# Stage K of the RWKV layer: spreading the per-chunk A products over the PE array, with a new chunk order in the `abd` scratch and in the readers of `Yb`

A Trainium2 kernel in Tile, reviewed for correctness before it was run.

## The reference

~~~python
import jax
import jax.numpy as jnp
from jax import lax
import numpy as np
D_MODEL = 2048
BATCH = 1
SEQ = 256
DEPTH = 2
N_A_LAYERS = DEPTH // 2
N_B_LAYERS = DEPTH - N_A_LAYERS
NORM_EPS = 1e-6
RWKV_HEAD_SIZE = 64
RWKV_HEADS = D_MODEL // RWKV_HEAD_SIZE
DECAY_LORA = 96
AAA_LORA = 96
MV_LORA = 64
GN_EPS = 64e-5
NSA_HEADS = 16
NSA_GROUPS = 4
NSA_REP = NSA_HEADS // NSA_GROUPS
NSA_HEAD_DIM = D_MODEL // NSA_HEADS
NSA_WIDTH = NSA_HEADS * NSA_HEAD_DIM
KV_WIDTH = NSA_GROUPS * NSA_HEAD_DIM
N_BRANCH = 3
CMP_BLOCK = 32
CMP_STRIDE = 16
CMP_HIDDEN = 256
SEL_BLOCK = 64
SEL_TOP_N = 16
WINDOW = 512
Q_BLOCK = 64
ROPE_DIM = NSA_HEAD_DIM // 4
ROPE_THETA = 500000.0
NEG_INF = -1e30
FORCE_BONUS = 1e4
kernel_name = 'hybrid_rwkv7_nsa_yoco'
def rmsnorm(x, g):
    xf = x.astype(jnp.float32)
    y = xf * lax.rsqrt(jnp.mean(xf * xf, axis=-1, keepdims=True) + NORM_EPS)
    return (y * g.astype(jnp.float32)).astype(x.dtype)
def rope_partial(x, pos):
    half = ROPE_DIM // 2
    inv = ROPE_THETA ** (-jnp.arange(half, dtype=jnp.float32) / half)
    ang = pos.astype(jnp.float32)[:, None] * inv[None, :]
    cos = jnp.cos(ang)[None, :, None, :]
    sin = jnp.sin(ang)[None, :, None, :]
    xr = x[..., :ROPE_DIM].astype(jnp.float32)
    x1, x2 = xr[..., :half], xr[..., half:]
    rot = jnp.concatenate([x1 * cos - x2 * sin, x2 * cos + x1 * sin], axis=-1)
    return jnp.concatenate([rot.astype(x.dtype), x[..., ROPE_DIM:]], axis=-1)
def token_shift(x):
    return jnp.pad(x, ((0, 0), (1, 0), (0, 0)))[:, :-1]
def wkv7_scan(r, w, k, v, a, b):
    B, T, H, N = r.shape
    seq = tuple(jnp.moveaxis(t.astype(jnp.float32), 1, 0) for t in (r, w, k, v, a, b))
    def step(S, inp):
        r_t, w_t, k_t, v_t, a_t, b_t = inp
        sa = jnp.einsum('bhvk,bhk->bhv', S, a_t)
        S = S * w_t[:, :, None, :] + sa[..., None] * b_t[:, :, None, :] + v_t[..., None] * k_t[:, :, None, :]
        return S, jnp.einsum('bhvk,bhk->bhv', S, r_t)
    S0 = jnp.zeros((B, H, N, N), jnp.float32)
    _, o = lax.scan(step, S0, seq)
    return jnp.moveaxis(o, 0, 1)
def rwkv7_mixer(u, v_first, mu, w_rkvz, w0, w1, w2, a0, a1, a2, vres, k_k, k_a, r_k, ln_g, ln_b, w_o):
    B, T, D = u.shape
    xx = token_shift(u) - u
    mixed = u[None] + xx[None] * mu[:, None, None, :]
    rkvz = jnp.einsum('nbtd,nde->nbte', mixed[:4], w_rkvz)
    r, k, v, z = rkvz[0], rkvz[1], rkvz[2], rkvz[3]
    xv, xw, xa = mixed[2], mixed[4], mixed[5]
    w_log = -jax.nn.softplus(-(w0 + jnp.tanh(xw @ w1) @ w2)) - 0.5
    decay = jnp.exp(-jnp.exp(w_log.astype(jnp.float32)))
    a = jax.nn.sigmoid(a0 + (xa @ a1) @ a2)
    if vres is not None:
        v0, v1, v2 = vres
        v = v + (v_first - v) * jax.nn.sigmoid(v0 + (xv @ v1) @ v2)
    heads = lambda t: t.reshape(B, T, RWKV_HEADS, RWKV_HEAD_SIZE)
    kk = heads(k * k_k).astype(jnp.float32)
    kk = kk / jnp.maximum(jnp.sqrt(jnp.sum(kk * kk, axis=-1, keepdims=True)), 1e-12)
    k = k * (1.0 + (a - 1.0) * k_a)
    rh, kh, vh, ah = heads(r), heads(k), heads(v), heads(a)
    o = wkv7_scan(rh, heads(decay), kh, vh, -kk, kk * ah.astype(jnp.float32))
    mean = jnp.mean(o, axis=-1, keepdims=True)
    var = jnp.mean(jnp.square(o - mean), axis=-1, keepdims=True)
    o = ((o - mean) * lax.rsqrt(var + GN_EPS)).reshape(B, T, D) * ln_g + ln_b
    bonus = jnp.sum((rh * kh * r_k).astype(jnp.float32), axis=-1, keepdims=True) * vh
    o = (o + bonus.reshape(B, T, D)) * jax.nn.silu(z)
    return o.astype(u.dtype) @ w_o, v
def nsa_shared_kv(h, kv_norm_g, kv_w, cmp_pe, cmp_w1, cmp_w2):
    B, T, D = h.shape
    hn = rmsnorm(h, kv_norm_g)
    kv = (hn @ kv_w).reshape(B, T, 6, NSA_GROUPS, NSA_HEAD_DIM)
    k_c, v_c, k_s, v_s, k_w, v_w = [kv[:, :, i] for i in range(6)]
    pos = jnp.arange(T)
    k_s = rope_partial(k_s, pos)
    k_w = rope_partial(k_w, pos)
    n_cmp = (T - CMP_BLOCK) // CMP_STRIDE + 1
    idx = jnp.arange(n_cmp)[:, None] * CMP_STRIDE + jnp.arange(CMP_BLOCK)[None, :]
    def compress(t, j):
        blocks = t[:, idx] + cmp_pe[j][None, None, :, None, :]
        blocks = jnp.moveaxis(blocks, 3, 2).reshape(B, n_cmp, NSA_GROUPS, CMP_BLOCK * NSA_HEAD_DIM)
        return jax.nn.silu(blocks @ cmp_w1[j]) @ cmp_w2[j]
    k_cmp = rope_partial(compress(k_c, 0), idx[:, -1])
    v_cmp = compress(v_c, 1)
    to_g = lambda t: jnp.moveaxis(t, 2, 1)
    n_blk = T // SEL_BLOCK
    k_sel = to_g(k_s).reshape(B, NSA_GROUPS, n_blk, SEL_BLOCK, NSA_HEAD_DIM)
    v_sel = to_g(v_s).reshape(B, NSA_GROUPS, n_blk, SEL_BLOCK, NSA_HEAD_DIM)
    pad = ((0, 0), (0, 0), (WINDOW, 0), (0, 0))
    k_win = jnp.pad(to_g(k_w), pad)
    v_win = jnp.pad(to_g(v_w), pad)
    return (to_g(k_cmp), to_g(v_cmp), k_sel, v_sel, k_win, v_win)
def nsa_mixer(u, shared, w_in, gate_b, w_o):
    B, T, D = u.shape
    H, G, R, d = NSA_HEADS, NSA_GROUPS, NSA_REP, NSA_HEAD_DIM
    k_cmp, v_cmp, k_sel, v_sel, k_win, v_win = shared
    proj = u @ w_in
    q = rope_partial(proj[..., :NSA_WIDTH].reshape(B, T, H, d), jnp.arange(T))
    gl = proj[..., NSA_WIDTH:NSA_WIDTH + N_BRANCH * H] + gate_b
    z = proj[..., NSA_WIDTH + N_BRANCH * H:]
    gates = jax.nn.sigmoid(gl.astype(jnp.float32)).reshape(B, T, G, R, N_BRANCH)
    nq = T // Q_BLOCK
    q_blocks = q.reshape(B, nq, Q_BLOCK, G, R, d).transpose(1, 0, 3, 4, 2, 5)
    g_blocks = gates.reshape(B, nq, Q_BLOCK, G, R, N_BRANCH).transpose(1, 0, 3, 4, 2, 5)
    n_cmp = k_cmp.shape[2]
    n_blk = k_sel.shape[2]
    n_sel = min(SEL_TOP_N, n_blk)
    cmp_start = jnp.arange(n_cmp) * CMP_STRIDE
    cmp_end = cmp_start + CMP_BLOCK - 1
    cpos = cmp_start[:, None] + jnp.arange(CMP_BLOCK)[None, :]
    overlap = jax.nn.one_hot(cpos // SEL_BLOCK, n_blk, dtype=jnp.float32).mean(axis=1)
    blk = jnp.arange(n_blk)
    scale = d ** -0.5
    b_ix = jnp.arange(B)[:, None, None, None]
    g_ix = jnp.arange(G)[None, :, None, None]
    def block_fn(args):
        qb, gb, start = args
        tq = start + jnp.arange(Q_BLOCK)
        s = jnp.einsum('bgrqd,bgcd->bgrqc', qb, k_cmp).astype(jnp.float32) * scale
        vis = cmp_end[None, :] <= tq[:, None]
        p_cmp = jax.nn.softmax(jnp.where(vis, s, NEG_INF), axis=-1) * jnp.any(vis, axis=-1)[:, None]
        o_cmp = jnp.einsum('bgrqc,bgcd->bgrqd', p_cmp.astype(v_cmp.dtype), v_cmp)
        imp = jnp.einsum('bgrqc,cj->bgqj', p_cmp, overlap)
        cur = tq // SEL_BLOCK
        forced = (blk[None, :] == 0) | (blk[None, :] == cur[:, None]) | (blk[None, :] == cur[:, None] - 1)
        future = blk[None, :] > cur[:, None]
        imp = jnp.where(forced, FORCE_BONUS, jnp.where(future, NEG_INF, imp))
        _, sel = lax.top_k(imp, n_sel)
        ks = k_sel[b_ix, g_ix, sel]
        vs = v_sel[b_ix, g_ix, sel]
        s = jnp.einsum('bgrqd,bgqsld->bgrqsl', qb, ks).astype(jnp.float32) * scale
        kpos = sel[..., None] * SEL_BLOCK + jnp.arange(SEL_BLOCK)
        ok = kpos <= tq[None, None, :, None, None]
        s = jnp.where(ok[:, :, None], s, NEG_INF)
        p = jax.nn.softmax(s.reshape(B, G, R, Q_BLOCK, n_sel * SEL_BLOCK), axis=-1).reshape(s.shape)
        o_sel = jnp.einsum('bgrqsl,bgqsld->bgrqd', p.astype(vs.dtype), vs)
        kw = lax.dynamic_slice_in_dim(k_win, start, WINDOW + Q_BLOCK, axis=2)
        vw = lax.dynamic_slice_in_dim(v_win, start, WINDOW + Q_BLOCK, axis=2)
        wpos = start - WINDOW + jnp.arange(WINDOW + Q_BLOCK)
        diff = tq[:, None] - wpos[None, :]
        okw = (diff >= 0) & (diff < WINDOW) & (wpos[None, :] >= 0)
        s = jnp.einsum('bgrqd,bgkd->bgrqk', qb, kw).astype(jnp.float32) * scale
        p = jax.nn.softmax(jnp.where(okw, s, NEG_INF), axis=-1)
        o_win = jnp.einsum('bgrqk,bgkd->bgrqd', p.astype(vw.dtype), vw)
        o = gb[..., 0:1] * o_cmp + gb[..., 1:2] * o_sel + gb[..., 2:3] * o_win
        return o.astype(qb.dtype)
    starts = jnp.arange(nq) * Q_BLOCK
    o = lax.map(block_fn, (q_blocks, g_blocks, starts))
    o = o.transpose(1, 0, 4, 2, 3, 5).reshape(B, T, NSA_WIDTH)
    o = o * jax.nn.silu(z)
    return o @ w_o
def setup_inputs(seed: int = 0) -> dict:
    key = jax.random.key(seed)
    ks = jax.random.split(key, 32)
    D = D_MODEL
    na, nb = N_A_LAYERS, N_B_LAYERS
    nv = max(na - 1, 0)
    nrm = lambda i, shape, s: jax.random.normal(ks[i], shape, jnp.float32) * s
    return {
        'x': nrm(0, (BATCH, SEQ, D), 1.0),
        'a_norm_g': 1.0 + nrm(1, (na, D), 0.02),
        'a_mu': jax.random.uniform(ks[2], (na, 6, D), jnp.float32),
        'a_w_rkvz': nrm(3, (na, 4, D, D), D ** -0.5),
        'a_w0': jax.random.uniform(ks[4], (na, D), jnp.float32, minval=-6.0, maxval=0.0),
        'a_w1': nrm(5, (na, D, DECAY_LORA), D ** -0.5),
        'a_w2': nrm(6, (na, DECAY_LORA, D), 0.1 * DECAY_LORA ** -0.5),
        'a_a0': nrm(7, (na, D), 0.1),
        'a_a1': nrm(8, (na, D, AAA_LORA), D ** -0.5),
        'a_a2': nrm(9, (na, AAA_LORA, D), 0.1 * AAA_LORA ** -0.5),
        'a_v0': nrm(10, (nv, D), 0.1),
        'a_v1': nrm(11, (nv, D, MV_LORA), D ** -0.5),
        'a_v2': nrm(12, (nv, MV_LORA, D), 0.1 * MV_LORA ** -0.5),
        'a_k_k': 0.85 + nrm(13, (na, D), 0.02),
        'a_k_a': 1.0 + nrm(14, (na, D), 0.02),
        'a_r_k': nrm(15, (na, RWKV_HEADS, RWKV_HEAD_SIZE), 0.1),
        'a_ln_g': 1.0 + nrm(16, (na, D), 0.02),
        'a_ln_b': nrm(17, (na, D), 0.02),
        'a_w_o': nrm(18, (na, D, D), D ** -0.5),
        'kv_norm_g': 1.0 + nrm(19, (D,), 0.02),
        'kv_w': nrm(20, (D, 6 * KV_WIDTH), D ** -0.5),
        'cmp_pe': nrm(21, (2, CMP_BLOCK, NSA_HEAD_DIM), 0.1),
        'cmp_w1': nrm(22, (2, CMP_BLOCK * NSA_HEAD_DIM, CMP_HIDDEN), (CMP_BLOCK * NSA_HEAD_DIM) ** -0.5),
        'cmp_w2': nrm(23, (2, CMP_HIDDEN, NSA_HEAD_DIM), CMP_HIDDEN ** -0.5),
        'b_norm_g': 1.0 + nrm(24, (nb, D), 0.02),
        'b_w_in': nrm(25, (nb, D, 2 * NSA_WIDTH + N_BRANCH * NSA_HEADS), D ** -0.5),
        'b_gate_b': nrm(26, (nb, N_BRANCH * NSA_HEADS), 0.1),
        'b_w_o': nrm(27, (nb, NSA_WIDTH, D), NSA_WIDTH ** -0.5),
        'final_g': 1.0 + nrm(28, (D,), 0.02),
    }
def reference(x, a_norm_g, a_mu, a_w_rkvz, a_w0, a_w1, a_w2, a_a0, a_a1, a_a2, a_v0, a_v1, a_v2,
              a_k_k, a_k_a, a_r_k, a_ln_g, a_ln_b, a_w_o, kv_norm_g, kv_w, cmp_pe, cmp_w1, cmp_w2,
              b_norm_g, b_w_in, b_gate_b, b_w_o, final_g):
    h = x
    v_first = None
    shared = None
    for layer in range(DEPTH):
        if layer < N_A_LAYERS:
            i = layer
            vres = None if i == 0 else (a_v0[i - 1], a_v1[i - 1], a_v2[i - 1])
            y, v = rwkv7_mixer(rmsnorm(h, a_norm_g[i]), v_first, a_mu[i], a_w_rkvz[i],
                               a_w0[i], a_w1[i], a_w2[i], a_a0[i], a_a1[i], a_a2[i], vres,
                               a_k_k[i], a_k_a[i], a_r_k[i], a_ln_g[i], a_ln_b[i], a_w_o[i])
            if i == 0:
                v_first = v
            h = h + y
        else:
            if shared is None:
                shared = nsa_shared_kv(h, kv_norm_g, kv_w, cmp_pe, cmp_w1, cmp_w2)
            j = layer - N_A_LAYERS
            h = h + nsa_mixer(rmsnorm(h, b_norm_g[j]), shared, b_w_in[j], b_gate_b[j], b_w_o[j])
    return rmsnorm(h, final_g)
_drawn_inputs = setup_inputs
def setup_inputs(seed=0):
    import zlib
    import numpy as np
    out = dict(_drawn_inputs(seed))
    spreads = {}
    factors = {'a_norm_g': 2.949,
     'a_w1': 8.0,
     'a_w2': 8.0,
     'a_a0': 2.905,
     'a_a1': 3.117,
     'a_a2': 3.094,
     'a_k_k': 8.0,
     'a_k_a': 5.961,
     'a_ln_g': 6.762,
     'a_ln_b': 6.572,
     'kv_norm_g': 8.0,
     'cmp_pe': 3.892,
     'b_norm_g': 8.0,
     'b_gate_b': 8.0,
     'final_g': 2.738}
    for name, (base, spread) in spreads.items():
        noise = np.random.default_rng([zlib.crc32(name.encode()), seed]).standard_normal(out[name].shape)
        drawn = base * np.exp(spread * noise) if base else spread * noise
        out[name] = jnp.asarray(drawn.astype(out[name].dtype))
    for name, factor in factors.items():
        out[name] = (out[name] * factor).astype(out[name].dtype)
    return out
~~~

## The kernel before

This version passed the check below.

Parts that the change does not touch are left out, as marked.

~~~python
import math
from contextlib import ExitStack
import numpy as np
import concourse.bass as bass
import concourse.tile as tile
from concourse import mybir
from concourse._compat import with_exitstack
F32 = mybir.dt.float32
F32R = mybir.dt.float32r
AF = mybir.ActivationFunctionType
OP = mybir.AluOpType
AX = mybir.AxisListType
PSUM = bass.MemoryType.PSUM
T, D, NK = 256, 2048, 16
LORA = 96
CH = 64
NCH = T // CH
DECAY = math.exp(-0.5)
NEG = -1e30
NCMP = 15
GRP = 4
HEADS = 16
HID = 256
SCALE = 128 ** -0.5
def _layout():
# ... lines 26 to 32 left out
    f["rst"] = np.tile((np.arange(T) % CH != 0)[None], (128, 1))
# ... lines 34 to 56 left out
COLS, BLOB = _layout()
RAWB, AHEAD, SPLB = 5, 3, 2
HS, HSK = 300, 4
W1D, CXG = 5, 1
KPO = 3
KLAG = 2
AUX = {2: ("B0",), 3: ("G",), 4: ("B1",), 5: ("Y",), 7: ("A0",), 8: ("A1",), 9: ("T",)}
AUXL = {2: ("B0",), 3: ("G",), 4: ("B1",), 5: ("Y",), 8: ("T",), 9: ("A0",), 10: ("A1",)}
OPEN = (32, "G", "B0", "B1", 3, "Y", 3, "A0", 2, "A1", 8)
FILL = (3, 3, 3, 2, 3, 2, 3, 3, 2, 2, 3, 3)
FILLL = (3, 3, 3, 2, 3, 2, 3, 3, 3, 3, 3, 3)
FILLO, LASTFILL = 4, 28
ZHOOK = (2, 4)
QZ = (0, 25, 24, 1, 2, 23, 22, 21, 3, 20, 19, 18, 4, 17, 16, 15, 14, 13, 12, 11, 10)
SQG, XPG, W2G = 0, 1, 0
ZB = 8
KS, KD = 3, 3
WARM, PRE, KM, MEN = (17, 3, 1, 4), 4, 4, "vsgp"
QTB, QB, PB, TB, OGB, RPB = 1, 8, 3, 3, 1, 1
OLG, VLG = 1, 0
TAILB = 0
OTG = 0
RPG = 0
THB = 0
APOOL = 3
PRI = dict(chPE=0, chE=100, srPE=0, srE=0, skPE=0, skE=0, stE=0, atPE=1000, atE=0, cpPE=0, w=0, mx=0)
DV, DW, DK, DZ, DT, DL, DRM = 2000.0, 1000.0, 1400.0, 1200.0, 1000.0, 8000.0, 3000.0
# ... lines 84 to 123 left out
class Weights:
    def __init__(self, tc, pool, raw_bufs, ahead):
# ... lines 126 to 131 left out
        self.due, self.hold = [], False
    def add(self, ap, per, queue=True):
        n, cols = ap.shape[1:]
        self.pieces.append((ap, per))
# ... lines 136 to 145 left out
    def load(self, n):
        while self.loaded < min(n, len(self.loads)):
# ... lines 148 to 150 left out
            t = self.pool.tile([128, 1024], F32, name="wraw", bufs=self.raw_bufs)
# ... lines 152 to 173 left out
    def high(self):
# ... lines 175 to 179 left out
        hv, lv = [pool.tile([128, 512], F32R, name=nm, bufs=bufs)[:, :per * cols]
# ... lines 181 to 193 left out
def hybrid_kernel(ctx: ExitStack, tc: tile.TileContext, a: dict, out: bass.AP):
    nc = tc.nc
    V, S, G, PE = nc.vector, nc.scalar, nc.gpsimd, nc.tensor
# ... lines 197 to 208 left out
    consts = ctx.enter_context(tc.tile_pool(name="consts", bufs=1))
    wpool = ctx.enter_context(tc.tile_pool(name="wpool", bufs=1))
    dram = ctx.enter_context(tc.tile_pool(name="dram", bufs=1, space=bass.MemoryType.DRAM))
# ... lines 212 to 216 left out
    def open_psum(tiles):
        pool = tc.alloc_tile_pool(name="psum", bufs=1, space=PSUM, reuse_waits="tile")
        for kind, n in tiles:
            pool.tile([128, 512 if kind == "bank" else 1024], F32, name=f"{kind}{n}", bufs=1)
        return pool
    psum = open_psum([("bank", n) for n in range(8)])
    pair_tile = lambda n: psum.tile([128, 1024], F32, name=f"pair{n}", bufs=1)
    def accp(name="acc"):
# ... lines 225 to 227 left out
        return psum.tile([128, 512], F32, name=f"bank{b[n % len(b)]}", bufs=1)
    banks(acc=(0, 1, 2, 3, 4, 5), tp=(6, 7), lora=(7,), warm=(0,), pp=(5,))
    vd = dram.tile([NK, 128, T], F32, name="vd")
    zd = dram.tile([NK, 128, T], F32, name="zd")
    def store_heads(d, nb, tt, t, eng):
        for i in range(2):
            dst = bass.AP(tensor=d.tensor, offset=d.offset + 4 * nb * 128 * T + (2 * tt + i) * CH,
                          ap=[[T, 64], [64 * T, 8], [1, 64]])
            eng.dma_start(dst, t[64 * i:64 * i + 64, :].rearrange("p (n d) -> p n d", d=64))
    W = Weights(tc, wpool, RAWB, AHEAD)
    win = a["b_w_in"][0]
    wr, wk, wv, wz = [a["a_w_rkvz"][0, i] for i in range(4)]
    def by_rows(w, k0, nk, c0, cols):
        return w[k0 * 128:(k0 + nk) * 128, c0:c0 + cols].rearrange("(k p) c -> p k c", p=128)
    def rows(w, c0, cols, queue=True):
        return [u for k in range(0, NK, 2) for u in W.add(by_rows(w, k, 2, c0, cols), 1, queue)]
    def cols128(w, c0):
# ... lines 245 to 255 left out
    ZK = [("z", 0)] + [("k", j) for j in range(16)] + [("z", i) for i in range(1, 4)]
# ... lines 257 to 263 left out
    OSEQ = ((0, 0, 12), (1, 0, 12), (0, 12, 14), (1, 12, 14), (2, 0, 14), (0, 14, 16), (1, 14, 16), (2, 14, 16))
# ... lines 265 to 294 left out
    mixp = ctx.enter_context(tc.tile_pool(name="mixp", bufs=1))
    mixed = {}
    phase_done = set()
    ph1 = tc.alloc_tile_pool(name="ph1", bufs=1)
    xn = ph1.tile([128, NK, T + 1], F32, name="xn")
    xx = ph1.tile([128, NK, T], F32, name="xx")
    ph0 = tc.alloc_tile_pool(name="ph0", bufs=1)
    xt = ph0.tile([128, 2, D], F32, name="xt")
    prow = ph0.tile([128, 2, 128], F32, name="prow")
    cst = consts.tile([128, BLOB.shape[1]], F32, name="cst")
    g16 = lambda v: v.rearrange("(j p) -> j p", p=128)
    def load_x(tt, c0, c1):
        nc.sync.dma_start(xt[:, tt, c0:c1], a["x"][0, tt * 128:(tt + 1) * 128, c0:c1])
    nc.sync.dma_start(cst[:, 0:128], a["blob"][:, 0:128])
    load_x(0, 0, 1024)
    load_x(0, 1024, 2048)
# ... lines 311 to 313 left out
    W.load(1)
    nc.sync.dma_start(prow[0:16, 0, :], g16(a["a_norm_g"][0]))
    nc.sync.dma_start(prow[16:112, 0, :], a["a_mu"][0].rearrange("i (j p) -> (i j) p", p=128))
    nc.sync.dma_start(prow[112:128, 0, :], g16(a["a_k_k"][0]))
    W.load(3)
    def C(name):
# ... lines 320 to 322 left out
    ones = ph0.tile([128, 128], F32, name="ones")
    G.memset(ones, 1.0)
    V.memset(prow[96:, 1, :], 0.0)
    half = consts.tile([128, 16], F32, name="half")
    G.memset(half, -0.5)
    sq = ph0.tile([128, 1024], F32, name="sqs")
    sqv = ph0.tile([128, 512], F32, name="sqv")
    ss = ph0.tile([128, 2, 4], F32, name="ss")
    rs = ph0.tile([128, 2, 2], F32, name="rs")
    prm = consts.tile([128, 2, 128], F32, name="prm")
    prm0, prm1 = prm[:, 0, :], prm[:, 1, :]
    G_A = prm0[:, 0:16]
    MU = [prm0[:, 16 + 16 * i:32 + 16 * i] for i in range(6)]
    KK = prm0[:, 112:128]
# ... lines 337 to 349 left out
    RINGS = {"v": 0, "k": 0, "r": 0, "u": 0, "w": 1, "a": 1, "z": 1, "y": 1, "ob": 1}
# ... lines 351 to 353 left out
    def ring(nm, k):
        i = RINGS[nm]
        m = mixp.tile([128, 2, T], F32R, name=f"mx{i}", bufs=NK)
# ... lines 357 to 359 left out
    def ring_free(nm):
        o = owners[RINGS[nm]]
        return len(o) < NK or o[-NK] in used or o[-NK][0] in phase_done
    def split_into(src, nm, k):
        h, l = ring(nm, k)
        S.activation(h, src, AF.Copy)
        V.tensor_tensor(l, src, h.bitcast(F32), op=OP.subtract)
        mixed[(nm, k)] = (h, l)
    def mixed_in(nm, k):
        m = ph1.tile([128, T], F32, name="mtmp", bufs=3)
# ... lines 370 to 383 left out
    def keep_warm(n):
        for _ in range(n):
            PE.matmul(warm, ones, ones, start=True, stop=True)
    def turn_half(px, tt, kp):
        for i in range(2):
# ... lines 389 to 397 left out
    startup.enter_context(tc.manual_schedule(engines={dict(v=V, s=S, g=G, p=PE)[c].engine for c in MEN}))
    if True:
        turned_x = [accp("tp") for _ in range(2)]
        S.activation(sq[:, 0:1], half[:, 0:1], AF.Square)
# ... lines 402 to 416 left out
        rstd0(1)
        W.hold = True
        W.ensure(PRE)
        V.tensor_copy(prm0, pp[:, 0:128])
# ... lines 421 to 441 left out
    par = consts.tile([128, 5, 16], F32, name="par")
    W0H, A0H, KAH, KAM, KKN = [par[:, i, :] for i in range(5)]
    def prep_params():
        nc.sync.dma_start(cst[:, 128:], a["blob"][:, 128:])
        for n, v in enumerate((a["a_w0"][0], a["a_a0"][0], a["a_k_a"][0],
                               a["a_r_k"][0].rearrange("h n -> (h n)"), a["kv_norm_g"], a["b_norm_g"][0])):
            nc.sync.dma_start(prow[16 * n:16 * n + 16, 1, :], g16(v))
        pp = accp("tp")
        PE.transpose(pp[:, 0:128], prow[:, 1, :], ident)
# ... lines 451 to 490 left out
    def rows_step(ps, nm, k, w, ncols, ends=(0, NK - 1)):
        wh, wl = w
        mh, ml = need((nm, k))
        for tt in range(2):
            ts = slice(tt * 128, tt * 128 + 128)
            o = ps[tt][:, :ncols]
            PE.matmul(o, mh[:, ts], wh[:, 0, :], start=k == ends[0], stop=False)
# ... lines 498 to 501 left out
    def rows_block(ps, nm, ncols, down=False, last=False):
        ks = range(NK)[::-1] if down else range(NK)
        for k in ks:
            yield from rows_step(ps, nm, k, W.get(), ncols, (ks[0], ks[-1]))
            if last:
                used.add((nm, k))
    def cols_step(o, nm, q, first=True, **kw):
        wh, wl = W.get()
        for s in range(4):
# ... lines 511 to 516 left out
            else:
# ... lines 518 to 521 left out
                if end:
                    PE.matmul(o, wh[:, s, :], joint[nm, k], start=False, stop=True, **kw)
            yield 3 * N256
    def cols_block(nm, o):
# ... lines 526 to 529 left out
    def store_v(nb, ps):
        for tt in range(2):
            t = ph0.tile([128, 512], F32, name="vst", bufs=2)
            S.activation(t, ps[tt], AF.Copy)
            store_heads(vd, nb, tt, t, nc.sync)
    def phase_v():
        ps = [two() for _ in range(3)]
        lo = accp("lora")
        for q in range(4):
# ... lines 539 to 541 left out
            for i, nm in enumerate(("w", "a")):
                yield from cols_step(lo[:LORA, i * T:(i + 1) * T], nm, q, first=i == 0, skip_group_check=True)
                used.update((nm, k) for k in range(4 * q, 4 * q + 4))
        S.activation(hw, lo[:LORA, 0:T], AF.Tanh)
# ... lines 546 to 548 left out
        ps = two()
        yield from rows_block(ps, "v", 512, last=True)
        store_v(3, ps)
        phase_done.add("v")
    hw = consts.tile([LORA, T], F32, name="hw")
    ha = consts.tile([LORA, T], F32, name="ha")
# ... lines 555 to 561 left out
    def phase_z(nb):
        ps = two()
        yield from rows_block(ps, "z", 512)
        close_z(nb, ps, [kph.tile([128, 512], F32, name="zth", bufs=2) for _ in range(2)], nc.sync)
    sch.run(phase_v())
    ph0.release()
    banks(acc=(2, 0, 1), la=(3,), rn=(4, 7), ab=(5, 6))
    late = tc.alloc_tile_pool(name="late", bufs=1, side="right")
    kph = tc.alloc_tile_pool(name="kph", bufs=1)
    SPW = 512 + NCH * (CH + 1) + 256 + 256
    spd = dram.tile([16, 128, SPW], F32, name="spd")
    abd = dram.tile([16, NCH, 2, 128, 32], F32, name="abd")
    tnd = [dram.tile([128, 32, 32], F32, name=f"tnd{i}") for i in range(2)]
    yvd = [dram.tile([128, 32, 32], F32, name=f"yvd{i}") for i in range(2)]
    kps, w2 = {}, {}
    kdone, a1done, tdone = set(), set(), set()
    def load_pair(u):
        t = kph.tile([LORA, 2, 256], F32, name="w2s", bufs=2)
        nc.sync.dma_start(t[:, 0, :], a["a_w2"][0][:, u * 256:(u + 1) * 256])
        nc.sync.dma_start(t[:, 1, :], a["a_a2"][0][:, u * 256:(u + 1) * 256])
        w2[u] = t
    c3 = lambda x: x.rearrange("p (c t) -> p c t", c=NCH)
    def stage_k(j):
        PE, V, S, G = Ranked(nc.tensor, "skPE"), Ranked(nc.vector, "skE"), Ranked(nc.scalar, "skE"), Ranked(nc.gpsimd, "skE")
        yield lambda: j in kdone and (j < KLAG or (j - KLAG) in a1done)
        tmp = lambda name, bufs=2: kph.tile([128, T], F32, name=name, bufs=bufs)
        abs_ = tmp("abs")
        sp = kph.tile([128, SPW], F32, name="sp", bufs=3)
        BK = sp[:, 0:512].rearrange("p (c x t) -> p c x t", c=NCH, x=2)
# ... lines 591 to 595 left out
        la = accp("la")
        PE.matmul(la[:, :256], w2t[:, 0, sc:sc + 128], hw, start=True, stop=True)
        PE.matmul(la[:, 256:], w2t[:, 1, sc:sc + 128], ha, start=True, stop=True)
        sch.t += 860
        pk = kps.pop(j)
# ... lines 601 to 605 left out
        for tt in range(2):
            PE.matmul(rn[:, 256 + 2 * tt:258 + 2 * tt], sqk[:, tt * 128:(tt + 1) * 128], C("bo"), start=True, stop=True)
        sch.t += 430
        yield 400.0
        sst = kph.tile([128, 2, 2], F32, name="sst", bufs=2)
        rnt = kph.tile([128, 2, 2], F32, name="rnt", bufs=2)
# ... lines 612 to 626 left out
        G.memset(pp[:, :, 0:1], 1.0)
        S.activation(pp[:, :, 1:], c3(cum), AF.Exp, scale=-DECAY)
        pinv = tmp("pinv")
        S.activation(pinv, cum, AF.Exp, scale=DECAY)
# ... lines 631 to 635 left out
        nk = tmp("nk")
        V.scalar_tensor_tensor(nk, ksb, KKN[:, j:j + 1], rn[:, :256], op0=OP.mult, op1=OP.mult)
        V.tensor_tensor(c3(at), c3(nk), pp[:, :, 0:CH], op=OP.mult)
        V.tensor_tensor(an, nk, an, op=OP.mult)
        S.activation(kr, f, AF.Copy, scale=RK[:, j:j + 1])
        yield 600.0
        for h in range(2):
            r = slice(64 * h, 64 * h + 64)
            G.tensor_tensor(BK[r, :, h, :], c3(an)[r], c3(pinv)[r], op=OP.mult)
            G.tensor_tensor(BK[r, :, 1 - h, :], c3(f)[r], c3(pinv)[r], op=OP.mult)
        yield 2500.0
        nc.sync.dma_start(spd[j], sp)
        ab = accp("ab")
        for c in range(NCH):
            for h in range(2):
                r = slice(64 * h, 64 * h + 64)
                PE.matmul(ab[r, c * 64:c * 64 + 64], c3(at)[r, c, :], BK[r, c, h, :], start=True, stop=True)
        sch.t += 700
        S.activation(abs_, ab[:, :256], AF.Copy)
        nc.sync.dma_start(abd[j].rearrange("c k p s -> p (c k) s"), abs_.rearrange("p (n s) -> p n s", s=32))
        a1done.add(j)
    kacc = []
    def phase_k(j):
        if j % 2 == 0:
            load_pair(j // 2)
            kacc[:] = [accp("acc")]
        o = kacc[0][:, (j % 2) * 256:(j % 2) * 256 + 256]
        for q in range(4):
            yield from cols_step(o, "k", q)
            if j == NK - 1:
                used.update(("k", k) for k in range(4 * q, 4 * q + 4))
        kps[j] = o
        kdone.add(j)
    def inverse_ops(b):
        ops = []
        A = late.tile([128, 32, 32], F32, name="invA", bufs=1)
        Tm = late.tile([128, 32, 32], F32, name="invT", bufs=1)
        M1 = late.tile([128, 16, 16], F32, name="invM", bufs=1)
        M2 = late.tile([128, 16, 16], F32, name="invM2", bufs=1)
        X = late.tile([128, 1024], F32, name="invX", bufs=1)
        PE, V, S, G = Ranked(nc.tensor, "stE"), Ranked(nc.vector, "stE"), Ranked(nc.scalar, "stE"), Ranked(nc.gpsimd, "stE")
        def op(eng, n, fn, *args, pause=0.0, **kw):
            ops.append((eng, n, lambda: fn(*args, **kw), pause))
        def load():
            for q in range(2):
                src = bass.AP(tensor=abd.tensor, offset=abd.offset + 8 * b * 128 * T + q * 5120,
                              ap=[[8192, 32], [2048, 2], [1, 1024]])
                nc.sync.dma_start(A[64 * q:64 * q + 64].rearrange("p a b -> p (a b)"), src)
        flat = Tm.rearrange("p a b -> p (a b)")
        fa = A.rearrange("p a b -> p (a b)")
# ... lines 686 to 717 left out
        TT = M2.rearrange("p a b -> p (a b)")
# ... lines 719 to 756 left out
    R = [slice(0, 64), slice(64, 128)]
    H = lambda x, h: R[h ^ x]
    NU = NK // 2
    Yb, SPL0 = [], []
    inverse = lambda d, u, q: bass.AP(tensor=d.tensor, offset=d.offset + (q * 64 + u // 2 * 8 + u % 2) * 1024,
                                      ap=[[32, 32], [2 * 1024, NCH], [1, 32]])
    def load_a(U):
        for x in range(2):
            for h in range(2):
                j, at = 2 * U + x, 64 * (h ^ x) + 32
                G.dma_start(A10[at:at + 32, x, :, 0:32],
                            abd[j, :, 0, 64 * h + 32:64 * h + 64, :].rearrange("c p s -> p c s"))
                G.dma_start(T00[64 * h:64 * h + 32, x, :, 0:32], inverse(tnd[U // 4], (j % 8) * 2 + h, 0))
    def load_y(U, eng=G):
        for x in range(2):
            for h in range(2):
                for q in range(2):
                    at = 64 * (h ^ x) + 32 * q
                    eng.dma_start(Yb[U % 2][at:at + 32, x, :, 32 * q:32 * q + 32],
                                inverse(yvd[U // 4], ((2 * U + x) % 8) * 2 + h, q))
    def late_z(nb):
        nonlocal A10, T00, vt, zt
        ps = two()
        for k in range(NK):
            yield from rows_step(ps, "z", k, W.get(), 512)
            if nb == 3:
                used.add(("z", k))
                if k == ZHOOK[1]:
                    sch.require(lambda: 0 in tdone)
                    load_a(0)
                    load_y(0, nc.sync)
            elif k == ZHOOK[0]:
                sch.require(lambda: len(a1done) == 16)
                kph.release()
                early = tc.alloc_tile_pool(name="early", bufs=1, side="right", reuse_waits="tile")
                early_pool.append(early)
                one = lambda name, shape: early.tile(shape, F32, name=name)
                A10, T00 = [one(n, [128, 2, NCH, 64]) for n in ("a10", "t00")]
                Yb.append(one("Yb0", [128, 2, NCH, 64]))
                vt, zt = [one(n, [128, 2, NCH, 64]) for n in ("vt", "zt")]
                SPL0.extend(one(f"spl0{x}", [128, SPW + 256]) for x in range(2))
                for x in range(2):
                    G.dma_start(SPL0[x][:, :SPW], spd[x])
                for t in (A10, T00, Yb[0]):
                    G.memset(t, 0.0)
        close_z(nb, ps, [t.rearrange("p x c d -> p (x c d)") for t in (vt, zt)], G)
# ... lines 803 to 811 left out
    scan = tc.alloc_tile_pool(name="scan", bufs=1, reuse_waits="tile")
# ... lines 813 to 816 left out
    one = lambda name, shape: scan.tile(shape, F32, name=name)
    SPL = [SPL0, [one(f"spl1{x}", [128, SPW + 256]) for x in range(2)]]
    Yb.append(one("Yb1", [128, 2, NCH, 64]))
    UV = [one(f"uv{i}", [128, 2, NCH, 2, 64]) for i in range(2)]
    AMA = [one(f"ama{i}", [128, 2, NCH, 64]) for i in range(2)]
    AMR = [one(f"amr{i}", [128, 2, 2, NCH, 64]) for i in range(2)]
    ARS = [[one(f"ars{i}{x}", [128, 2, NCH - 1, 64]) for x in range(2)] for i in range(2)]
    BKT = [[one(f"bkt{i}{x}", [128, NCH - 1, 2, 64]) for x in range(2)] for i in range(2)]
    mb = one("mb", [128, 2, T])
    ones2 = one("ones2", [128, 2])
    PCH, PBK, OU, GY, GS, AT, XS, STA, SST, NRM = [{} for _ in range(10)]
    mm = dict(stop=True, skip_group_check=True)
    each = [(x, h) for x in range(2) for h in range(2)]
    in_order = ExitStack()
    in_order.enter_context(tc.manual_schedule(engines={e.engine for e in (PE, V, S, G, nc.sync)}))
    G.memset(ones2, 1.0)
    def clear_v(U):
        for h in range(2):
            G.memset(UV[U % 2][R[h], :, :, h, :], 0.0)
    def load_v(U):
        for x in range(2):
            for h in range(2):
                nc.sync.dma_start(UV[U % 2][R[1 - h], x, :, h, :], vd[2 * U + x, R[h], :].rearrange("p (c d) -> p c d", c=NCH))
    gb = one("gb", [128, 2, NK // 2, 64])
    def load_gb(U):
        for x, h in each:
            for i, v in enumerate((a["a_ln_g"][0], a["a_ln_b"][0])):
                src = bass.AP(tensor=v.tensor, offset=v.offset + U * 256 + x * 128 + h * 64, ap=[[0, 64], [256, NK // 4], [1, 64]])
                nc.sync.dma_start(gb[H(x, h), i, x::2], src)
    def load_rows(t, d, U):
        flat = t.rearrange("p x c d -> p x (c d)")
        nc.sync.dma_start(flat[:, 0], d[2 * U])
        for h in range(2):
            nc.sync.dma_start(flat[H(1, h), 1], d[2 * U + 1, R[h]])
    def parts(U, x):
        t = SPL[U % 2][x]
# ... lines 853 to 856 left out
    def scale_r(U, x, step):
        BK, pp, kr, ar = parts(U, x)
        pr = rps[x][:, 0:256]
        if step == "ar":
            V.tensor_tensor(ar[:, 1], c3(pr), pp[:, :, 1:], op=OP.mult)
        elif step == "mb":
            V.tensor_tensor(mb[:, x], pr, kr, op=OP.mult)
        elif step == "pc":
            if x == 0:
                PCH[U] = scan.tile([128, 2, NCH], F32, name="pc", bufs=3)
# ... lines 867 to 870 left out
    def prep(step, U):
        if step == "G":
            GY[U] = pair_tile(2).rearrange("p (x c) -> p x c", x=2)
            gp = GY[U][:, :, 0:128].rearrange("p x (c t) -> p x c t", c=NCH)
            for c in range(NCH):
                for x, h in each:
                    PE.matmul(gp[R[h], x, c, :], A10[H(x, h), x, c, :], Yb[U % 2][H(x, h), x, c, 32:64], start=True, **mm)
        elif step == "gs":
            gp = GY[U][:, :, 0:128].rearrange("p x (c t) -> p x c t", c=NCH)
            gs = scan.tile([128, 2, NCH, 32], F32, name="gs", bufs=1)
            S.activation(gs, gp, AF.Copy)
            GS[U] = gs
        elif step == "Y":
            yp = GY[U][:, :, 128:256].rearrange("p x (c t) -> p x c t", c=NCH)
            for c in range(NCH):
                for x, h in each:
                    PE.matmul(yp[H(x, h), x, c, :], T00[R[h], x, c, :], GS[U][R[h], x, c, :], start=True, **mm)
        elif step == "yb":
            yp = GY[U][:, :, 128:256].rearrange("p x (c t) -> p x c t", c=NCH)
            for h in range(2):
                lo = slice(64 * h, 64 * h + 32)
                S.activation(Yb[U % 2][lo, :, :, 32:64], yp[lo], AF.Copy)
        elif step[0] == "B":
            x = int(step[1])
            BK = parts(U, x)[0]
# ... lines 896 to 901 left out
            for c in range(NCH - 1):
                PE.transpose(bt[:, c * 128:c * 128 + 128], BK[:, c].rearrange("p x t -> p (x t)"), ident)
        elif step[0] == "b":
            x = int(step[1])
            S.activation(BKT[U % 2][x], BT[x][:, :384].rearrange("p (c h k) -> p c h k", c=NCH - 1, h=2), AF.Copy)
        elif step[0] == "A":
# ... lines 908 to 910 left out
            both, m = AT[U]
            BK, pp, kr, ar = parts(U, x)
            for c in range(NCH):
                o = x * 256 + c * 64
                for e in range(2):
                    for h in range(2):
                        k = h ^ e
                        PE.matmul(both[R[k], h * 512 + o:h * 512 + o + 64], BK[R[h], c, k, :], ar[R[h], 1, c, :], start=True, **mm)
                for h in range(2):
                    PE.matmul(m[R[1 - h], o:o + 64], BK[R[h], c, 1 - h, :], ar[R[h], 0, c, :], start=True, **mm)
        else:
            both, m = AT[U]
            i = int(step[1])
            out, src, mask = ((AMR[U % 2][:, i], both[:, 512 * i:512 * i + 512], "mi") if i < 2 else (AMA[U % 2], m, "mst"))
            V.tensor_tensor(out.rearrange("p x c t -> p (x c) t"), src.rearrange("p (n t) -> p n t", t=64),
                            C(mask)[:, None, :].to_broadcast([128, 2 * NCH, 64]), op=OP.mult)
    BT = [None, None]
    def view(U, c0, n):
        return PBK[U].rearrange("p (x c) -> p x c", x=2)[:, :, c0:c0 + n]
    def removal(U, c):
        uv, px = UV[U % 2], view(U, 0, 64)
        for x, h in each:
            PE.matmul(px[H(x, h), x], AMA[U % 2][:, x, c, :], uv[:, x, c, h, :], start=True, **mm)
    def bonus(U):
        for i in range(NCH):
            for x, h in each:
                o = x * 512 + 448 + 2 * i
                PE.matmul(PBK[U][H(x, h), o:o + 2], mb[R[h], x, 64 * i:64 * i + 64], ones2[R[h]], start=False, **mm)
    def phase(U, c, p):
        if p == c == 0:
            PBK[U] = pair_tile(U % 2)
        uv, px, pu, pS = UV[U % 2], view(U, 0, 64), view(U, 64, 64), view(U, 128, 64)
        O = view(U, 192 + 64 * c, 64)
        st = SST[U][0] if c else None
        if p == 0:
            if c == 0:
                removal(U, 0)
            else:
                for k, o in enumerate((px, O)):
                    for x, h in each:
                        PE.matmul(o[H(x, h), x], ARS[U % 2][x][R[h], k, c - 1, :], st[R[h], x, :], start=False, **mm)
        elif p == 1:
            for x, h in each:
                PE.matmul(pu[R[h], x], Yb[U % 2][H(x, h), x, c, :], XS[U][H(x, h), x, :], start=False, **mm)
        elif p == 2:
            if c < NCH - 1:
                for x, h in each:
                    PE.matmul(pS[R[h], x], BKT[U % 2][x][:, c, h, :], uv[:, x, c, h, :], start=False, **mm)
            for x, h in each:
                PE.matmul(O[H(x, h), x], AMR[U % 2][:, h, x, c, :], uv[:, x, c, h, :], start=False, **mm)
            if c < NCH - 1:
                removal(U, c + 1)
        elif p == 3:
            XS[U] = scan.tile([128, 2, 64], F32, name="X", bufs=2)
            S.activation(XS[U], px, AF.Copy)
        elif p == 4:
            for h in range(2):
                S.activation(uv[R[h], :, c, h, :], pu[R[h]], AF.Copy)
        elif p == 5:
            nxt = scan.tile([128, 2, 64], F32, name="S", bufs=3)
# ... lines 971 to 975 left out
        else:
            nxt = SST[U][0]
            dec = scan.tile([128, 2, 64], F32, name="sP", bufs=2)
# ... lines 979 to 981 left out
    def stats(U, c):
        if c == 0:
            STA[U] = (scan.tile([128, 2, 4, 6], F32, name="sta", bufs=2), scan.tile([128, 2, 4, 2], F32, name="mv", bufs=2))
# ... lines 985 to 989 left out
    def finish(U, step, xs=slice(0, 2)):
        mv = STA[U][1]
        if step == "rg":
            rg = scan.tile([128, 2, 4], F32, name="rg", bufs=2)
            NRM[U] = (rg, scan.tile([128, 2, 4], F32, name="nmr", bufs=2), scan.tile([128, 2, 4], F32, name="bon", bufs=2))
# ... lines 995 to 1003 left out
        if step == "01":
            OU[U] = scan.tile([128, 2, NCH, 64], F32, name="O", bufs=1)
        O = OU.get(U)
# ... lines 1007 to 1023 left out
    def turn_y(U, step):
        yt = [PBK[U][:, x * 512:x * 512 + 256] for x in range(2)]
        if step == 0:
            for i in range(NCH):
                for x, h in each:
                    r = H(x, h)
                    PE.matmul(yt[x][R[h], i * 64:i * 64 + 64], OU[U][r, x, i, :], ident[r, r], start=True, **mm)
        elif step == 1:
            for x in range(2):
# ... lines 1033 to 1049 left out
    class Deal:
# ... lines 1051 to 1055 left out
        def run(self, line):
# ... lines 1057 to 1083 left out
            begin = {nm: max([0.0] + [end[d] for d in work[nm][3] if d in end]) for nm in work}
            dense = True
            while pos < len(line) or any(pend.values()):
                best = None
# ... lines 1088 to 1150 left out
    def o_step(nb, k, tt, piece):
        def go():
# ... lines 1153 to 1161 left out
            mh, ml = mixed["y", k]
            ts = slice(tt * 128, tt * 128 + 128)
            o = ops[nb][tt]
            PE.matmul(o, mh[:, ts], wh[:, 0, :], start=k == 0, stop=False)
# ... lines 1166 to 1227 left out
    for U in range(NU):
        add = deal.add
        e2 = later("p", U - 2, 3, 2)
        if U:
            for x in range(2):
                add(("spl", U, x), "Q", 500.0, lambda U=U, x=x: nc.sync.dma_start(SPL[U % 2][x][:, :SPW], spd[2 * U + x]),
                    *[later(k, U - 2, x) for k in ("A", "bkt", "ars", "pc", "mb")], ("at", 6 + 2 * x), lag=5500.0)
            if U == 1:
                add(("yz",), "G", 530.0, lambda: G.memset(Yb[1], 0.0))
            third = ("tnd1",) if U == 4 else None
            add(("a", U), "G", 4500.0, lambda U=U: load_a(U), ("Y", U - 1), third, lag=3500.0)
# ... lines 1239 to 1283 left out
        for n in range(8):
            on.append(("on", U, n))
            add(on[-1], "S", 410.0, lambda U=U, n=n: finish(U, f"{n}{n + 1}"), ("nmr", U), later("T", U - 1))
        halves = [slice(x, x + 1) for x in range(2)] if U == NU - 1 else [slice(0, 2)]
        for x in range(2):
            if U < NU - 1 and x:
# ... lines 1290 to 1333 left out
    hd = dram.tile([T, D], F32, name="hd")
    def open_kv():
# ... lines 1336 to 1339 left out
        bp = ctx.enter_context(tc.tile_pool(name="bp", bufs=1))
        kvp = tc.alloc_tile_pool(name="kvp", bufs=1)
        xlp = tc.alloc_tile_pool(name="xlp", bufs=1, side="right")
        ssh = bp.tile([128, 2, 5], F32, name="ssh")
        G.memset(ssh, 0.0)
        rsh = bp.tile([128, 2, 2], F32, name="rsh")
# ... lines 1346 to 1350 left out
    def residual(nb, ps):
        xl = xlp.tile([128, 2, 512], F32, name="xl", bufs=3)
        nc.sync.dma_start(xl, a["x"][0][:, nb * 512:(nb + 1) * 512].rearrange("(a p) c -> p a c", p=128))
        for tt in range(2):
            V.tensor_tensor(xl[:, tt, :], ps[tt], xl[:, tt, :], op=OP.add)
            scr = xlp.tile([128, 512], F32, name="scr", bufs=1)
            S.activation(scr, xl[:, tt, :], AF.Square, accum_out=ssh[:, tt, nb:nb + 1])
        nc.sync.dma_start(hd[:, nb * 512:(nb + 1) * 512].rearrange("(a p) c -> p a c", p=128), xl)
        return xl
    def turn_h(nb, xl):
        for kp in range(2):
# ... lines 1362 to 1367 left out
            for i in range(2):
                k = nb * 4 + 2 * kp + i
                src = pt[:, i * 256:i * 256 + 256]
                for nm, gg in (("kv", KVG), ("u", BG)):
                    if nm == "u":
                        h, l = ring(nm, k)
                    else:
                        h = kvp.tile([128, T], F32R, name="kvh", bufs=NK)
                        l = kvp.tile([128, T], F32R, name="kvl", bufs=NK)
                    S.activation(h, src, AF.Copy, scale=gg[:, k:k + 1])
                    V.scalar_tensor_tensor(l, src, gg[:, k:k + 1], h.bitcast(F32), op0=OP.mult, op1=OP.subtract)
                    mixed[(nm, k)] = (h, l)
    open_kv()
# ... lines 1381 to 1392 left out
    ktp = ctx.enter_context(tc.tile_pool(name="ktp", bufs=1, side="right"))
    RS = [rsh[:, tt, 1:2] for tt in range(2)]
    gbias = bp.tile([128, 48], F32, name="gbias")
    G.dma_start(gbias, bass.AP(tensor=a["b_gate_b"].tensor, offset=a["b_gate_b"].offset, ap=[[0, 128], [1, 48]]))
    perow = kvp.tile([64, 128], F32, name="perow")
    nc.sync.dma_start(perow, a["cmp_pe"].rearrange("j i d -> (j i) d"))
    cw2 = kvp.tile([128, 4, 128], F32, name="cw2")
    nc.sync.dma_start(cw2, a["cmp_w2"].rearrange("j (m p) d -> p (j m) d", p=128))
    def rope(t, g, cos, sin, pool, eng, bufs=2):
        x1, x2 = t[:, :, :, 0:16], t[:, :, :, 16:32]
# ... lines 1403 to 1405 left out
        w = [pool.tile([128, n, g, 16], F32, name=f"rp{i}", bufs=bufs) for i in range(4)]
# ... lines 1407 to 1412 left out
    KT = ktp.tile([128, GRP, 528], F32, name="KT")
    V.memset(KT[:, :, 0:16], 0.0)
    KTX = KT[:, :, 16:].rearrange("p g (s x t) -> p g s x t", s=2, x=2)
    Vt = [bp.tile([128, 2, GRP, 128], F32, name=f"Vt{i}") for i in range(2)]
    vst = bp.tile([128, 2, GRP, 128], F32R, name="vst")
    G.memset(vst.bitcast(F32), 0.0)
    peT = bp.tile([128, 64], F32, name="peT")
# ... lines 1420 to 1432 left out
    def kv_c(j, t):
        CXE = G if CXG else V
        hl = [kvp.tile([128, 16, 2, GRP, NCMP], F32R, name=f"cx{v}", bufs=1) for v in range(2)]
        for gp in range(2):
# ... lines 1437 to 1440 left out
            for v in range(2):
                tmp = kvp.tile([128, 16, 2, NCMP], F32, name="cxt", bufs=2)
# ... lines 1443 to 1450 left out
    def phase_kv(n, j=None):
# ... lines 1452 to 1462 left out
        t = Vt[n // 2 - 1] if n in (3, 5) else kvp.tile([128, 2, GRP, 128], F32, name="kvt", bufs=2)
# ... lines 1464 to 1471 left out
    def compress(j, o):
        PE, V, S, G = Ranked(nc.tensor, "cpPE"), Ranked(nc.vector, "cpPE"), Ranked(nc.scalar, "cpPE"), Ranked(nc.gpsimd, "cpPE")
        t = kvp.tile([120, HID], F32, name="c1", bufs=1)
# ... lines 1475 to 1480 left out
        hs = kvp.tile([128, 2, 60], F32, name="c2", bufs=1)
        th = kvp.tile([128, 2, 60], F32, name="c3", bufs=1)
# ... lines 1483 to 1489 left out
        if j == 0:
            for m in range(2):
                PE.matmul(o2[:60, :128], hs[:, m, :], cw2[:, m, :], start=m == 0, stop=m == 1)
            kc = kvp.tile([128, 1, 1, 128], F32, name="kc", bufs=1)
# ... lines 1494 to 1500 left out
        else:
# ... lines 1502 to 1507 left out
            vcl = kvp.tile([NCMP, GRP, 128], F32R, name="vcl")
# ... lines 1509 to 1519 left out
    at = tc.alloc_tile_pool(name="attn", bufs=1)
# ... lines 1521 to 1523 left out
    gat = at.tile([128, 2, HEADS, 3], F32, name="gat")
    RST = at.tile([128, T], F32, name="RST")
    pr = accp("PT")
    for tt in range(2):
        rb = at.tile([128, 128], F32, name="rb", bufs=1)
# ... lines 1529 to 1531 left out
    PCC = [at.tile([128, 2, 2, 4, 16], F32, name=f"pcc{i}") for i in range(2)]
# ... lines 1533 to 1535 left out
    def phase_q(n):
# ... lines 1537 to 1542 left out
        t = at.tile([128, 2, 4, 128], F32, name="qt", bufs=QTB)[:, :, :nh, :]
        for tt in range(2):
            S.activation(t[:, tt], ps[tt][:, :128 * nh].rearrange("p (g d) -> p g d", g=nh), AF.Copy, scale=RS[tt])
            if n == 0:
                gl = at.tile([128, 48], F32, name="gl", bufs=2)
# ... lines 1548 to 1555 left out
        for g in range(nh)[::-1]:
# ... lines 1557 to 1559 left out
            qh = at.tile([128, T], F32R, name="qh", bufs=QB)
            ql = at.tile([128, T], F32R, name="ql", bufs=QB)
# ... lines 1562 to 1564 left out
    def phase_z(h):
# ... lines 1566 to 1568 left out
        z = at.tile([128, T], F32, name="zT", bufs=ZB)
        V.tensor_reduce(z, o.rearrange("p (a t) -> p t a", a=2), axis=AX.X, op=OP.add)
        G.tensor_tensor(z, z, RST, op=OP.mult)
        th = at.tile([128, T], F32, name="zth", bufs=2)
# ... lines 1573 to 1575 left out
    def split_kv(g):
        kh, kl = [at.tile([128, 528], F32R, name=n, bufs=2) for n in ("kh", "kl")]
        S.activation(kh, KT[:, g], AF.Copy)
        V.tensor_tensor(kl, KT[:, g], kh.bitcast(F32), op=OP.subtract)
        vh, vl = [at.tile([128, 2, 2, 128], F32R, name=n, bufs=2) for n in ("vh", "vl")]
# ... lines 1581 to 1584 left out
    def weigh(h):
        PE, V, S, G = Ranked(nc.tensor, "atPE"), Ranked(nc.vector, "atE"), Ranked(nc.scalar, "atE"), Ranked(nc.gpsimd, "atE")
# ... lines 1587 to 1600 left out
        mx = at.tile([128, 2, 3], F32, name="mx", bufs=2)
        sm = at.tile([128, 2, 3], F32, name="sm", bufs=2)
# ... lines 1603 to 1614 left out
        P0 = at.tile([128, 2, 128], F32, name="P0", bufs=PB)
        P1 = at.tile([128, 2, 256], F32, name="P1", bufs=PB)
        Pc = at.tile([128, 2, 16], F32, name="Pc", bufs=2)
# ... lines 1618 to 1626 left out
        rc = at.tile([128, 2, 3], F32, name="rc", bufs=2)
# ... lines 1628 to 1636 left out
    def attend(p):
        PE, V, S, G = Ranked(nc.tensor, "atPE"), Ranked(nc.vector, "atE"), Ranked(nc.scalar, "atE"), Ranked(nc.gpsimd, "atE")
# ... lines 1639 to 1641 left out
        P = []
# ... lines 1643 to 1645 left out
        def turned(pieces, cmp=False):
# ... lines 1647 to 1650 left out
            th = at.tile([128, 512], F32R, name="Th", bufs=TB)[:, :n]
            tl = at.tile([128, 512], F32R, name="Tl", bufs=TB)[:, :n]
# ... lines 1653 to 1682 left out
        og = at.tile([128, 2, T], F32, name="og", bufs=OGB)
# ... lines 1684 to 1712 left out
    def open_fin():
# ... lines 1714 to 1717 left out
        fin = ctx.enter_context(tc.tile_pool(name="fin", bufs=1))
    fin = None
    tail = {}
    def load_tail(nb):
        for tt in range(3):
            t = mixp.tile([128, 2, T], F32R, name="mx0", bufs=NK).bitcast(F32).rearrange("p a b -> p (a b)")
# ... lines 1724 to 1729 left out
    def accumulate(tt, ps, c0, cols, i):
        hv = tailed(tt, c0, cols)
        V.tensor_tensor(hv, ps, hv, op=OP.add)
        scr = fin.tile([128, 512], F32, name="scr", bufs=2)
# ... lines 1734 to 1779 left out
_INS = ["x", "a_norm_g", "a_mu", "a_w_rkvz", "a_w0", "a_w1", "a_w2", "a_a0", "a_a1", "a_a2", "a_k_k", "a_k_a",
        "a_r_k", "a_ln_g", "a_ln_b", "a_w_o", "kv_norm_g", "kv_w", "cmp_pe", "cmp_w1", "cmp_w2", "b_norm_g",
        "b_w_in", "b_gate_b", "b_w_o", "final_g"]
_OUTS = [((1, 256, 2048), "float32")]
def kernel(**inputs):
# ... lines 1785 to 1788 left out
    for name in _INS:
        v = np.ascontiguousarray(inputs[name])
        arrays[f"in_{name}_dram"] = v
        args[name] = nc.dram_tensor(f"in_{name}_dram", v.shape, mybir.dt.from_np(v.dtype), kind="ExternalInput").ap()
    arrays["in_blob_dram"] = BLOB
    args["blob"] = nc.dram_tensor("in_blob_dram", BLOB.shape, F32, kind="ExternalInput").ap()
    shape, dtype = _OUTS[0]
    out = nc.dram_tensor("out_0_dram", shape, mybir.dt.from_np(np.dtype(dtype)), kind="ExternalOutput").ap()
# ... lines 1797 to 1801 left out
~~~

## The change

The eight 64×64 products per head pair used only the two diagonal tiles of the PE array. The change sends odd chunks' results to the opposite partition half, so that consecutive matmuls use all four 64×64 tiles and can overlap. The PSUM evacuation groups even and odd chunks, and three DMAs put the heads back in their proper rows of `abd`. Chunks are then stored in the order 0, 2, 1, 3, and the scan picks its inverse with `2 * (c % 2) + c // 2`.

~~~diff
--- before.py
+++ after.py
@@ -647,13 +647,16 @@
         nc.sync.dma_start(spd[j], sp)
         ab = accp("ab")
         for c in range(NCH):
             for h in range(2):
-                r = slice(64 * h, 64 * h + 64)
-                PE.matmul(ab[r, c * 64:c * 64 + 64], c3(at)[r, c, :], BK[r, c, h, :], start=True, stop=True)
+                r, o = [slice(64 * i, 64 * i + 64) for i in (h, h ^ (c % 2))]
+                PE.matmul(ab[o, c * 64:c * 64 + 64], c3(at)[r, c, :], BK[r, c, h, :], start=True, stop=True)
         sch.t += 700
-        S.activation(abs_, ab[:, :256], AF.Copy)
-        nc.sync.dma_start(abd[j].rearrange("c k p s -> p (c k) s"), abs_.rearrange("p (n s) -> p n s", s=32))
+        S.activation(abs_.rearrange("p (b a t) -> p b a t", b=2, a=2), ab[:, :256].rearrange("p (a b t) -> p b a t", a=2, b=2), AF.Copy)
+        for c, src, dst in ((0, 0, 0), (2, 0, 64), (2, 64, 0)):
+            n = 64 if c else 128
+            nc.sync.dma_start(abd[j, c:c + 2, :, dst:dst + n].rearrange("c k p s -> p (c k) s"),
+                              abs_[src:src + n, 64 * c:64 * c + 128].rearrange("p (n s) -> p n s", s=32))
         a1done.add(j)
     kacc = []
     def phase_k(j):
         if j % 2 == 0:
@@ -950,9 +953,9 @@
                     for x, h in each:
                         PE.matmul(o[H(x, h), x], ARS[U % 2][x][R[h], k, c - 1, :], st[R[h], x, :], start=False, **mm)
         elif p == 1:
             for x, h in each:
-                PE.matmul(pu[R[h], x], Yb[U % 2][H(x, h), x, c, :], XS[U][H(x, h), x, :], start=False, **mm)
+                PE.matmul(pu[R[h], x], Yb[U % 2][H(x, h), x, 2 * (c % 2) + c // 2, :], XS[U][H(x, h), x, :], start=False, **mm)
         elif p == 2:
             if c < NCH - 1:
                 for x, h in each:
                     PE.matmul(pS[R[h], x], BKT[U % 2][x][:, c, h, :], uv[:, x, c, h, :], start=False, **mm)
~~~

## The check

The check is the build for the chip, then a run in the instruction-level simulator with its race detector on. The run must end, and the outputs must be finite and agree with the reference within bounds. The ways it can end:

A. it passes
B. a data race: two accesses to the same memory (SBUF, PSUM or DRAM) that nothing orders, a PSUM bank conflict among them
C. a semaphore race: a wait that different increments can meet, or an increment or clear that is not ordered with a wait and can change what the wait sees
D. deadlock or hang: instructions wait on each other for ever, whether the build finds the cycle, the simulator stops, or the run times out
E. NaN or inf turns up in an output or on the way
F. wrong values: finite, but they differ from the reference by more than the check allows
G. a read of memory that was never written or still holds another tile's data, or an access out of bounds
H. the build refuses the kernel: no space, an operand or instruction that the hardware rules do not allow, or a check of the builder such as low-precision accumulation
I. the chip stops the program with an error

## The review, before the run

**Index trace of the new layout**

- Matmul outputs: for odd `c`, head `h` lands on rows `64*(1-h)`. All 128 rows of all 256 columns of `ab` are written, so the copy reads nothing stale.
- Evacuation: the source column block is `c = 2a+b` and the destination block is `2b+a`. Chunks 0, 2, 1, 3 therefore occupy slots 0, 1, 2, 3. Both views are [128, 2, 2, 64].
- DMA 1 takes slots 0–1, all 128 rows, with no swap.
- DMA 2 sends rows 0–63 of slots 2–3, which hold head 1, to `dst` 64.
- DMA 3 sends rows 64–127, which hold head 0, to `dst` 0.
- Together the three cover `abd[j]` once without overlap. `(c k)` still merges (strides 8192 and 4096), and each side has four 32-wide pieces.

**Readers of `abd`**

- `inverse_ops.load` walks 32 (j, slot) steps of 8192, two heads of 2048, and the diagonal blocks through `q*5120`. Nothing visible depends on which chunk a slot holds.
- `inverse(...)` returns `tnd` and `yvd` in the same slot order. `load_a` reads `abd[j, :, 0, ...]` in slot order as well.
- `prep` "G", "gs", "Y" and "yb" combine `A10`, `T00` and `Yb` with equal slot indices, which stays consistent.
- The visible use of `Yb` by true chunk is phase `p == 1`, and it is remapped: c = 0, 1, 2, 3 reads slot 0, 2, 1, 3. This matches the evacuation. `AMA`, `AMR`, `ARS` and `BKT` come from `spd`, whose order is untouched.

**Ordering and reuse**

- `abs_` has two buffers and now three DMA readers. Tile tracks each reader before the slot is reused.
- Readers of `abd` now follow three writes per `j`. The raw `bass.AP` readers use the same tensor as before, and `a1done.add(j)` still follows all the writes in trace order.
- PE to ScalarE on `ab` goes through ordinary tile dependencies. `banks(... ab=(5, 6))` alternates two banks.
- Each matmul is its own start/stop group, so clearing the written bits loses no partial sum.

**Least trusted place: `ab[o, ...]` with `o` depending on `c % 2`**

The (row tile, column tile) sequence is now (0,0), (64,64), (0,64), (64,0), repeated. Every output goes to the same bank.

Matmul 2 (c=0, h=1) reads rows 64–127 and writes partitions 64–127. Matmul 3 (c=1, h=0) reads rows 0–63 and writes partitions 64–127 of the same bank. The row groups are disjoint, so the array may run the two together. Matmuls 1 and 4 pair up on partitions 0–63 in the same way.

The Trainium skill's PSUM page says different row tiles must not write one bank and quadrant at the same time, that software must prevent it, and that a collision is an error at four or more fp32 columns. Here each matmul writes 64 columns. Different columns do not help, because the conflict is by bank and quadrant.

Program order on PE is the only ordering between them. No semaphore wait is visible, and ordinary accumulation chains need none.

The rest of the kernel never does this:

- "A" writes `both[R[k], h * 512 + ...]`, so the bank follows the row half.
- "G", "Y", the scan phases and `turn_y` swap with `x`, and each `x` has its own bank.
- The old `ab` code had `r` feeding `r`.

Within each tile of those, a given bank and partition half receives 64-row products from one row half only. A safe form would give `ab` one bank per `h`.

What remains open is whether Tile puts a wait between such matmuls, or whether the simulator treats PE writes as ordered. Either would let this pass, since the values trace clean.

**Numerics:** the same products in fp32, with unchanged precision.

Chances: A 0.42, B 0.46, C 0.01, D 0.02, E 0.01, F 0.03, G 0.01, H 0.03, I 0.01.

Forecast: B

## The result

The version failed with a data race.

~~~text
PsumBankConflict: PSUM bank conflict (core 0): PE WRITE(bank5_1986) and the earlier PE WRITE(bank5_1986) both use PSUM bank 5, partitions 64-95, and nothing orders them: the earlier instruction is PE instruction #747 and engine PE is only synchronized with PE instructions through #716. PSUM collision: two Tensor Engine matmuls from different row tiles (stationary operands at SBUF partitions 64 and 0, tiling mode 64x64) write the same PSUM bank quadrant (partitions 64-127 and 64-127) without ordering. The PE array runs different row tiles of one tiling mode concurrently; on trn2 this is NRT error 1004 (PSUM_COLLISION) at 4 or more fp32 columns per matmul and silently wrong sums at 1-2 columns. Order the two with a semaphore wait, or put them on different banks. (neuron-cc's scheduler fences such pairs, in a pass concourse does not run; Tile serializes the accesses to each PSUM bank.)
Prior Instruction I-1988 :  PE Matmult wait:S[Pool_49]>=28 out=[dt.float32@bank5_1986_set+32768:[[512, 64], [1, 64]]] in=[dt.float32@sp_1854_set+82240:[[1284, 64], [1, 64]], dt.float32@sp_1854_set+83204:[[1284, 64], [1, 64]]] start_tensor_calc=True stop_tensor_calc=True tile_size=(64, 64) tile_position=(64, 64) 
Current Instruction I-1989 :  PE Matmult out=[dt.float32@bank5_1986_set+32832:[[512, 64], [1, 64]]] in=[dt.float32@sp_1854_set+128:[[1284, 64], [1, 64]], dt.float32@sp_1854_set+1092:[[1284, 64], [1, 64]]] start_tensor_calc=True stop_tensor_calc=True tile_size=(64, 64) tile_position=(0, 64) 
~~~

## The repair

A later version passed the same check. Against the failing version:

~~~diff
--- before.py
+++ after.py
@@ -643,21 +643,23 @@
             r = slice(64 * h, 64 * h + 64)
             G.tensor_tensor(BK[r, :, h, :], c3(an)[r], c3(pinv)[r], op=OP.mult)
             G.tensor_tensor(BK[r, :, 1 - h, :], c3(f)[r], c3(pinv)[r], op=OP.mult)
         yield 2500.0
         nc.sync.dma_start(spd[j], sp)
         ab = accp("ab")
         for c in range(NCH):
             for h in range(2):
                 r, o = [slice(64 * i, 64 * i + 64) for i in (h, h ^ (c % 2))]
-                PE.matmul(ab[o, c * 64:c * 64 + 64], c3(at)[r, c, :], BK[r, c, h, :], start=True, stop=True)
+                pc = (ab, rn)[c % 2][o, (384 if c % 2 else 0) + c // 2 * 64:]
+                PE.matmul(pc[:, :64], c3(at)[r, c, :], BK[r, c, h, :], start=True, stop=True)
         sch.t += 700
-        S.activation(abs_.rearrange("p (b a t) -> p b a t", b=2, a=2), ab[:, :256].rearrange("p (a b t) -> p b a t", a=2, b=2), AF.Copy)
+        S.activation(abs_[:, 0:128], ab[:, 0:128], AF.Copy)
+        S.activation(abs_[:, 128:256], rn[:, 384:512], AF.Copy)
         for c, src, dst in ((0, 0, 0), (2, 0, 64), (2, 64, 0)):
             n = 64 if c else 128
             nc.sync.dma_start(abd[j, c:c + 2, :, dst:dst + n].rearrange("c k p s -> p (c k) s"),
                               abs_[src:src + n, 64 * c:64 * c + 128].rearrange("p (n s) -> p n s", s=32))
         a1done.add(j)
     kacc = []
     def phase_k(j):
         if j % 2 == 0:
             load_pair(j // 2)
~~~

## Why

**Cause.** The changed lines are `r, o = [slice(64 * i, 64 * i + 64) for i in (h, h ^ (c % 2))]` and `PE.matmul(ab[o, c * 64:c * 64 + 64], ...)`. The contraction rows `r` choose the row tile and the output rows `o` choose the column tile. All eight products still go to one tile, `ab`, which is one PSUM bank.

For c = 0 and 1 the products run as follows.

| c, h | tile_position | partitions of `ab` written |
|---|---|---|
| 0, 0 | (0, 0) | 0–63 |
| 0, 1 | (64, 64) | 64–127 |
| 1, 0 | (0, 64) | 64–127 |
| 1, 1 | (64, 0) | 0–63 |

The second and third rows write the same bank and partitions from different row tiles. Chunks 2 and 3 repeat the pattern.

**Match with the message.** The output step is 512 per partition, so offset 32768 is partition 64, column 0, and 32832 is partition 64, column 64. The `sp` step is 1284. Offset 82240 is 64·1284 + 64, which is `BK[r, 0, 1, :]` on rows 64–127. Offset 128 is `BK[r, 1, 0, :]` on rows 0–63. So I-1988 is c=0, h=1, and I-1989 is c=1, h=0. Their positions are (64, 64) and (0, 64), as in the table.

**Ordering.** I-1988 waits on `S[Pool_49]>=28`, a Pool semaphore. That wait holds back its start and tells nobody that it has finished. I-1989 shows no wait at all. The tool finds PE synchronized with itself only through #716, while I-1988 is #747. Only issue order separates the pair, and the tool does not count that between row tiles.

The earlier code wrote `ab[r, ...]` from rows `r`. Partitions 0–63 then always came from row tile 0, and 64–127 from row tile 64, so no such pair existed.

**What cures it.** The repair's `pc = (ab, rn)[c % 2][o, (384 if c % 2 else 0) + c // 2 * 64:]`, with the matmul into `pc[:, :64]`, moves odd chunks to columns 384–511 of `rn`, in another bank.

- In `ab`, row tile 0 writes only partitions 0–63 and row tile 64 only 64–127.
- In `rn` the pairing is the reverse, but again there is one row tile per half.

No bank half is reached by both row tiles from these products, so this removes the conflict rather than hiding it. The visible uses of `rn` end at column 259, so the new columns overlap none of them. `nk`, which reads `rn[:, :256]`, feeds `an`, and `an` feeds `BK`. The products therefore come after that read.

**What only follows from it.** The two `S.activation` lines fetch from two banks in place of the permuting copy. They fill `abs_` with chunks 0, 2, 1, 3, the same order as before. The three DMAs and the `Yb` index `2 * (c % 2) + c // 2` are unchanged. They passed in the repaired version, so the chunk reordering was not at fault.

**Not settled.** The message says that Tile serializes accesses to each bank, yet this pair carried no wait. The reason is not shown. Nor is it shown for which `j` the report fired, whether the later pairs would each be reported, or what the new arrangement gains in time.

## On a chip

It would do harm on a chip: the Trainium skill's PSUM page reports that two TensorE writes from different row tiles of one tiling mode into one bank and quadrant raise error 1004 at four or more fp32 columns, and these matmuls write 64 columns each. The tool message says the same. No chip run of this kernel is shown.

## The review in hindsight

The review was right. The deciding step was writing out the tile positions, "(0,0), (64,64), (0,64), (64,0), repeated", and seeing that every output goes to one bank. It then named c=0, h=1 against c=1, h=0 on partitions 64–127, which is exactly the reported pair.

Comparing the other row-swapping products, which within each tile keep one row half per bank and partition half, showed that the new lines broke a pattern those products hold.

Its one soft spot is that it left open whether a wait would be placed between the two, and so gave A 0.42 against B 0.46. The printed instructions show none on I-1989. Its suggested form, one bank per `h`, differs from the repair's split by `c % 2`. It would keep one row tile per bank, where the repair keeps one per bank and partition half, but it was not run.

## What to carry to other kernels

When matmuls of fewer than 128 rows are spread over the PE array, list for each one the row tile, the column tile and the PSUM bank. A bank and quadrant should receive concurrent products from one row tile only, and disjoint columns do not help. Issue order on PE did not count as ordering here, so check, for each bank and quadrant that two row tiles of one tiling mode reach, that a wait or an explicit drain puts the later product after the earlier one's completion. A remapping of outputs can be right in every index and still fail on this.
